# A change to a kernel

A Trainium2 kernel in raw Bass. Each change is traced through the code before it is run; then its result is given, and at the end why.

## The inputs

From the reference program:

~~~python
D_MODEL = 1024
BATCH = 1
SEQ = 128
DEPTH = 2
DEC_BATCH = 1
DEC_SEQ = 512
PAST_LEN = 128
GRID_W = 64
HEAD_DIM = 64
AXIS_DIM = HEAD_DIM // 2
GQA_HEADS = 8
GQA_KV_HEADS = 2
DIFF_HEADS = 4
FOURIER_GROUPS = 4
FOURIER_GROUP_DIM = 128
FOURIER_WIDTH = FOURIER_GROUPS * FOURIER_GROUP_DIM
GQA_WIDTH = GQA_HEADS * HEAD_DIM
GQA_KV_WIDTH = GQA_KV_HEADS * HEAD_DIM
DIFF_QK_WIDTH = DIFF_HEADS * 2 * HEAD_DIM
DIFF_V_WIDTH = DIFF_HEADS * 2 * HEAD_DIM
N_BRANCHES = 3
IN_WIDTH = (FOURIER_WIDTH + GQA_WIDTH + 2 * GQA_KV_WIDTH + 2 * DIFF_QK_WIDTH
            + DIFF_V_WIDTH + N_BRANCHES * D_MODEL)
N_EXPERTS = 16
N_EXPERT_GROUPS = 4
EXPERTS_PER_GROUP = N_EXPERTS // N_EXPERT_GROUPS
TOP_K = 2
D_EXPERT = 256
ROPE_THETA = 10000.0
Q_BLOCK = 128
EPS = 1e-6
kernel_name = 'hybrid_fourier_gqa_diffattn_moe_prefix_dit_step'
F32 = jnp.float32
~~~

The reference program's inputs, by name, type and shape:

~~~text
x_prompt: float32 [1, 128, 1024]
x_sample: float32 [1, 512, 1024]
cache_gqa_k: float32 [1, 2, 128, 2, 64]
cache_gqa_v: float32 [1, 2, 128, 2, 64]
cache_diff_k: float32 [1, 2, 128, 4, 2, 64]
cache_diff_v: float32 [1, 2, 128, 4, 128]
c: float32 [1, 1024]
c_ctx: float32 [1024]
norm1_g: float32 [2, 1024]
w_mod: float32 [2, 1024, 6144]
b_mod: float32 [2, 6144]
w_in: float32 [2, 1024, 5888]
gqa_q_norm: float32 [2, 64]
gqa_k_norm: float32 [2, 64]
diff_lambda: float32 [2, 4, 64]
diff_subln_g: float32 [2, 128]
w_fourier: float32 [2, 512, 1024]
w_gqa_o: float32 [2, 512, 1024]
w_diff_o: float32 [2, 512, 1024]
w_out: float32 [2, 1024, 1024]
norm2_g: float32 [2, 1024]
w_router: float32 [1024, 16]
router_bias: float32 [16]
w_e_gate: float32 [2, 16, 1024, 256]
w_e_up: float32 [2, 16, 1024, 256]
w_e_down: float32 [2, 16, 256, 1024]
final_norm_g: float32 [1024]
~~~

## The kernel

This version passes the check below. Parts that the changes do not touch are left out, as marked.

~~~python
from contextlib import ExitStack
import numpy as np
import concourse.bass as bass
from concourse import mybir
F32 = mybir.dt.float32
F32R = mybir.dt.float32r
ALU = mybir.AluOpType
ACT = mybir.ActivationFunctionType
AX = mybir.AxisListType
P = 128
D = 1024
KD = D // P
DEPTH = 2
N_PROMPT, N_SAMPLE, N_PAST = 128, 512, 128
TOK = N_PROMPT + N_SAMPLE
TT = TOK // P
HALF = TOK // 2
KEYS = N_PAST + N_SAMPLE
HD = 64
QH, KVH, DH = 8, 2, 4
FG, FGD = 4, 128
BW = 512
IN_COLS = 2816
WC = 256
NE, NG, EPG = 16, 4, 4
DE = 256
EPS = 1e-6
NH = 3
CH_QG, CH_KVG, CH_QD, CH_KD, CH_VD, CH_GATE = 2, 4, 5, 7, 9, 11
# ... lines 30 to 32 left out
I32 = mybir.dt.int32
N_OVER = (2 * TOK - NE) // P
# ... lines 35 to 40 stand in the diff
        ctx.enter_context(nc.allow_non_contiguous_dma(reason="small strided loads"))
        base = (nc.sbuf_base + 63) // 64 * 64
        def at(name, shape, off, dt=F32):
            assert name not in names and off % 32 == 0
            names.add(name)
            return nc.alloc_sbuf_tensor_at(name, shape, dt, offset=base + off)
        K = 1024
        x_T = at("x_T", [P, KD, TOK], 0)
# ... lines 49 to 51 left out
        ident = at("ident", [P, P], o)
        ones = at("ones", [P, P], o + 512)
        cond_T = at("cond_T", [P, KD, 2], o + 1024)
        mod_T = [at(f"mod_T{i}", [P, 48, 2], off) for i, off in enumerate((o + 1088, o + 3072))]
# ... lines 56 to 62 left out
        wr = at("wr", [P, (KD + 1) * NE], o + 2304)
        bias_bc = at("bias_bc", [P, NE], o + 3456)
# ... lines 65 to 74 stand in the diff
        def pair(n):
            return psum[:, 2 * (n % 4):2 * (n % 4) + 2, :]
        def flat(n):
            return pair(n).rearrange("p a b -> p (a b)")
        sems = []
        def sem(name):
            s = ctx.enter_context(nc.semaphore(name))
            sems.append(s)
            return s
        h_rows = nc.dram_tensor("h_rows", (SLOTS, D), F32, kind="Internal").ap()
        y_rows = nc.dram_tensor("y_rows", (SLOTS, D), F32, kind="Internal").ap()
        s_small = sem("small_loaded")
        s_store = sem("stores_done")
        s_rows0 = sem("h_rows_cleared")
        n_t, n_h, n_hi, n_lo = (sem(x) for x in ("norm_scaled", "norm_h", "norm_hi", "norm_lo"))
# ... lines 90 to 92 left out
        n1_sq, n1_std, n1_step, n1_bc, n1_rstd = (sem(f"norm1_{x}") for x in ("squares", "std", "step", "spread", "rstd"))
        def modulate_act(act, h, mul, shift, kc):
            act.wait_ge(n_t, kc + 1)
# ... lines 96 to 104 stand in the diff
                if kc >= 1:
                    dve.wait_ge(n_h, 2 * kc)
                    dve.tensor_copy(h_hi[:, kc - 1, :], h[:, (kc - 1) % NH, :]).then_inc(n_hi, 1)
# ... lines 108 to 113 stand in the diff
            pool.wait_ge(n_hi, kc + 1)
            pool.tensor_tensor(h_lo[:, kc, :], h[:, kc % NH, :], h_hi[:, kc, :].bitcast(F32),
                               ALU.subtract).then_inc(n_lo, 1)
# ... lines 117 to 121 left out
        def add_gated(dve, f, src, gate, done):
            parts = ((0, 0, 0, P), (1, 0, P, HALF), (1, 1, 0, HALF))
            for s, hf, c0, c1 in parts:
                xs = x_T[:, f, hf * HALF + c0:hf * HALF + c1]
                ins = dve.scalar_tensor_tensor(out=xs, in0=src[:, hf, c0:c1], scalar=gate[:, f, s:s + 1], in1=xs,
                                               op0=ALU.mult, op1=ALU.add)
            ins.then_inc(done, 1)
        s_xl, s_xt, s_xe, s_c0, s_c1, s_c2, s_c3, s_c4 = (sem(x) for x in (
            "x_loaded", "x_turned", "x_evacuated", "cond_loaded", "cond_sigmoid", "cond_silu", "cond_turned", "cond_kept"))
        x_tok = at("x_tok", [P, TT, D], 20 * K)
# ... lines 132 to 140 stand in the diff
            act.dma_start(cond_r[0:1, :], a["c_ctx"].rearrange("(a n) -> a n", a=1)).then_inc(s_c0, 16)
# ... lines 142 to 184 stand in the diff
            dve.tensor_tensor(rs_diag[:, :, :], ident[:, :].unsqueeze(1).to_broadcast([P, TT, P]),
                              x_rs[:, :].unsqueeze(2).to_broadcast([P, TT, P]), ALU.mult).then_inc(n1_step, 1)
            dve.wait_ge(s_xe, KD)
        MC = 2 * D // 512
        MB2 = 2 * D // P
        wm = [at(f"wm{i}", [P, KD, 512], Z + 56 * K + 16 * K * i) for i in range(3)]
        mod_block = (0, 2, 1, 3)
        mod_rows = at("mod_rows", [P, 2, 512], Z + 104 * K)
        T = Z + 139 * K
# ... lines 194 to 196 left out
        lam_s = at("lam_s", [P, 2], T + 2 * K)
# ... lines 198 to 206 stand in the diff
        m_0, m_c, m_mm, m_ev, m_tr, m_cp, m_done, m_l, m_sg, s_row, s_lay = (sem(x) for x in (
            "cond_pad_cleared", "cond_pad_ready", "mod_product", "mod_evacuated", "mod_turned", "mod_kept", "mod_done", "lambda_step",
            "subln_gain", "gain_rows_loaded", "layer_small_loaded"))
        m_rt = sem("gain_rows_turned")
        M = Z
        raw = [at(f"raw{i}", [P, KD, WC], M + 8 * K * i) for i in range(2)]
        whi = [at(f"whi{i}", [P, KD, WC], M + 16 * K + 8 * K * i, F32R) for i in range(2)]
        wlo = [at(f"wlo{i}", [P, KD, WC], M + 32 * K + 8 * K * i, F32R) for i in range(2)]
# ... lines 215 to 221 left out
        R = M + 63 * K
# ... lines 223 to 234 left out
        rstd_mix = at("rstd_mix", [P, TOK], R + 7680)
        h_mix = at("h_mix", [P, NH, TOK], R)
# ... lines 237 to 266 left out
        w_hi, w_lo = sem("weights_hi"), sem("weights_lo")
# ... lines 268 to 279 left out
        o_full, o_add = sem("w_out_ready"), sem("residual_added")
# ... lines 281 to 303 left out
        att += [("d", h, t) for h in range(DH) for t in range(TT)]
# ... lines 305 to 314 stand in the diff
        def k_slice(i, m, c0, c1):
            kind, h, t = att[i]
            return k_T[HD * m:HD * m + HD, h // 2 if kind == "g" else 2 + h, c0:c1]
# ... lines 318 to 338 left out
        before = at("before", [P, P], Z + 143 * K + 256)
# ... lines 340 to 428 left out
        for layer in range(DEPTH):
            first, last = layer == 0, layer == DEPTH - 1
# ... lines 431 to 436 left out
            with nc.Block() as block:
                @block.sync
                def _(sp):
# ... lines 440 to 443 left out
                    def stream(i):
                        if i >= 2 + ahead:
                            sp.wait_ge(w_lo, i - 1 - ahead)
                        if i < N_WIN:
                            src = w_in[:, :, i * WC:(i + 1) * WC]
                        elif i < N_WIN + 12:
                            m, b = divmod(i - N_WIN, 3)
                            c0 = IN_COLS + b * D + m * WC
                            src = w_in[:, :, c0:c0 + WC]
                        else:
                            m = i - N_WIN - 12
                            src = w_out[:, :, m * WC:(m + 1) * WC]
                        sp.dma_start(raw[i % 2][:, :, :], src).then_inc(w_ld[i % 2], 16)
                    def load_mod0(j):
                        if j >= 3:
                            sp.wait_ge(m_mm, j - 2)
                        c0 = mod_block[j] * 512
# ... lines 461 to 488 left out
                    def load_rest(k):
# ... lines 490 to 496 left out
                        l, c0 = rest_columns(k)
# ... lines 498 to 504 left out
                    for n in range(12):
                        m, b = divmod(n, 3)
                        if n == 0:
                            sp.wait_ge(t_pv, NA)
                            sp.wait_ge(t_o, NA)
                            if first:
                                sp.wait_ge(m2_cp, 3)
                        if n >= 2:
                            sp.wait_ge(g_pfull, 2 * (n - 1))
                        sp.dma_start(pw[n % 2][:, :, :], w_br[b][:, :, m * WC:(m + 1) * WC]).then_inc(p_ld[n % 2], 16)
# ... lines 515 to 520 left out
                    if first:
                        sp.wait_ge(s_rows0, 16)
                @block.gpsimd
                def _(pool):
                    if first:
                        pool.memset(wr[:, KD * NE:(KD + 1) * NE], 0.0)
                        pool.memset(eps[:, :], EPS)
                        pool.memset(cond_pad[:, :, :], 0.0).then_inc(m_0, 1)
                    def lo(i):
# ... lines 530 to 538 stand in the diff
                    for i in range(2, N_WIN + 2):
                        lo(i)
                    for m in range(4):
# ... lines 542 to 544 left out
                        for fc in range(2):
                            pool.wait_ge(g_hi, 2 * m + fc + 1)
                            pool.tensor_tensor(mg_lo[:, 2 * m + fc, :], mg[:, fc, :], mg_hi[:, 2 * m + fc, :].bitcast(F32),
                                               ALU.subtract).then_inc(g_lo, 1)
# ... lines 549 to 551 left out
                def _(act):
                    def hi(i):
                        act.wait_ge(w_ld[i % 2], 16 * (i // 2 + 1 - ahead // 2))
                        act.activation(whi[i % 2][:, :, :], raw[i % 2][:, :, :], ACT.Copy).then_inc(w_hi, 1)
# ... lines 556 to 562 left out
                    def small_loads():
                        act.dma_start(qk_gain[:, 0, :], a["gqa_q_norm"][layer].partition_broadcast(P)).then_inc(s_lay, 16)
                        act.dma_start(qk_gain[:, 1, :], a["gqa_k_norm"][layer].partition_broadcast(P)).then_inc(s_lay, 16)
                        act.dma_start(sub_raw[:, :], a["diff_subln_g"][layer].rearrange("(p a) -> p a", a=1)).then_inc(s_lay, 16)
                        act.dma_start(lam_c[:, :], a["c_lambda"][layer].partition_broadcast(P)).then_inc(s_lay, 16)
# ... lines 568 to 577 stand in the diff
                                act.wait_ge(n1_sq, t)
                            act.activation(x_sq[:, :], x_tok[:, t, :], ACT.Square, accum_out=x_ss[:, t:t + 1]).then_inc(n1_sq, 1)
                        act.wait_ge(n1_sq, TT)
                        act.activation(x_std[:, :], x_ss[:, :], ACT.Sqrt, bias=eps[:, :], scale=1.0 / D).then_inc(n1_std, 1)
                    def keep_rows(j):
                        act.wait_ge(m_mm, j + 1)
                        if j >= 2:
                            act.wait_ge(m_tr, j - 1)
# ... lines 586 to 602 stand in the diff
                    for n, u in enumerate(units):
# ... lines 604 to 607 left out
                        elif u[0] == "ab":
                            act.activation(ab[:, u[1] % 2, :], flat(n)[:, 0:6 * P], ACT.Copy).then_inc(s_free, 1)
# ... lines 610 to 617 left out
                        elif u[0] == "z":
# ... lines 619 to 623 left out
                            if c == CH_KVG:
                                act.activation(v_tok[:, key_tile(t), 0:P], flat(n)[:, P:2 * P], ACT.Copy)
                                act.activation(z_s[:, i % 4, 0:P], flat(n)[:, 0:P], ACT.Copy).then_inc(s_free, 1)
                            elif c >= CH_VD:
                                c0 = P + (c - CH_VD) * WC
                                act.activation(v_tok[:, key_tile(t), c0:c0 + WC], flat(n)[:, 0:WC], ACT.Copy).then_inc(s_free, 1)
                            else:
                                if c in (CH_KD, CH_KD + 1) and t == 0:
                                    c0 = (c - CH_KD) * WC
                                    act.activation(k_out_d[:, c0:c0 + WC], flat(n)[:, 0:WC], ACT.Copy)
                                act.activation(z_s[:, i % 4, :], flat(n)[:, 0:WC], ACT.Copy).then_inc(s_free, 1)
# ... lines 635 to 645 left out
                        else:
                            c, t = u[1:]
                            kt = key_tile(t)
                            src = flat(n)[:, 0:WC].rearrange("p (c k) -> p c k", c=2)
                            if c in (CH_QG, CH_QG + 1, CH_QD, CH_QD + 1):
                                q0 = 2 * (c - CH_QG) if c < CH_QD else 4 + 2 * (c - CH_QD)
                                act.activation(q_T[:, q0:q0 + 2, t * P:(t + 1) * P], src, ACT.Copy,
                                               scale=SCALE).then_inc(s_free, 1)
# ... lines 654 to 662 stand in the diff
                        for m in range(2):
# ... lines 664 to 670 left out
                    def keep_T(i):
                        n, w = (2 if att[i][0] == "g" else 1), keys_of(i)
                        act.wait_ge(t_tr, i + 1)
                        if i == 0:
                            act.wait_ge(w_lo, N_WIN + (1 if first else 2) - ahead)
# ... lines 676 to 684 left out
                    act.wait_ge(t_o, NA)
                    for j in range(TT * DH):
# ... lines 687 to 689 left out
                        act.activation(prob[:, j % 4, 0:P], od[:, t, h, :], ACT.Square,
                                       accum_out=od_ss[:, j:j + 1]).then_inc(d_sq, 1)
                    act.wait_ge(d_1, 1)
                    act.activation(od_r[:, :], od_ss[:, :], ACT.Sqrt).then_inc(d_2, 1)
                    if first:
                        hi(N_WIN + 1)
                    for m in range(4):
                        for b in range(3):
# ... lines 698 to 704 left out
                            if (m, b) == (0, 0):
                                for h in range(DH):
                                    act.wait_ge(d_t, h + 1)
# ... lines 708 to 713 stand in the diff
                            act.wait_ge(g_acc, 4 * (m + 1))
                            act.activation(mg_hi[:, 2 * m + fc, :], mg[:, fc, :], ACT.Copy).then_inc(g_hi, 1)
                    act.wait_ge(g_pfull, 24)
                    for s in range(2):
                        for kc in range(KD):
                            ins = act.activation(diag[:, s, kc, :], ident[:, :], ACT.Copy, scale=shift2[:, kc, s:s + 1])
                    ins.then_inc(c_dg, 1)
                    for f in range(KD):
                        act.wait_ge(o_add, f + 1)
                        act.activation(xm[:, f, 0:P], x_T[:, f, 0:P], ACT.Copy, scale=mul2[:, f, 0:1])
                        act.activation(xm[:, f, P:TOK], x_T[:, f, P:TOK], ACT.Copy, scale=mul2[:, f, 1:2]).then_inc(r_x, 1)
# ... lines 725 to 733 left out
                def _(dve):
                    def scaled_gain(mul, col, g0, k0=0, n=KD):
                        return dve.scalar_tensor_tensor(
                            out=mul[:, k0:k0 + n, :], in0=mods[:, col + k0:col + k0 + n, :], scalar=1.0,
                            in1=gain_T[:, g0 + k0:g0 + k0 + n].unsqueeze(2).to_broadcast([P, n, 2]), op0=ALU.add, op1=ALU.mult)
                    def keep_mods(half):
                        for c in (4 * half, 8 + 4 * half):
# ... lines 741 to 746 stand in the diff
                        dve.wait_ge(m_cp, 4)
                        scaled_gain(mul1, 8, 0, 4, 4).then_inc(m_done, 1)
                    if first:
# ... lines 750 to 755 stand in the diff
                        dve.tensor_copy(bias_T[:, :, :], psum[:, 4, 0:P].rearrange("p (l c) -> p l c", l=DEPTH)[:, :, 16:64]).then_inc(m_cp, 1)
                        dve.wait_ge(m_cp, 2)
                        dve.wait_ge(m_tr, 2)
                        keep_mods(0)
                        dve.wait_ge(m_cp, 3)
# ... lines 761 to 769 stand in the diff
                    dve.tensor_reduce(lam_s[:, :], lam_pr[:, :, :], AX.X, ALU.add).then_inc(m_l, 1)
                    dve.tensor_scalar(sub_gain[:, :], sub_raw[:, :], lam_c[:, 1:2], None, ALU.mult).then_inc(m_sg, 1)
                    dve.wait_ge(m_l, 3)
                    dve.tensor_tensor(lam_d[:, :], lam_e[:, 1:2], lam_e[:, 0:1], ALU.subtract).then_inc(m_l, 1)
                    dve.wait_ge(m_l, 4)
                    dve.tensor_tensor(neg_lam[:, :], lam_d[:, :], lam_c[:, 0:1], ALU.subtract).then_inc(m_l, 1)
# ... lines 776 to 788 left out
                    def step(ins):
                        n_rope[0] += 1
                        ins.then_inc(s_r, 1)
                        dve.wait_ge(s_r, n_rope[0])
                    n_sqrt = 0
                    for i, (c, t) in enumerate(turned):
# ... lines 795 to 841 left out
                        else:
                            dve.tensor_tensor(outs[0], outs[0], tv, ALU.add).then_inc(s_rope, 1)
# ... lines 844 to 849 left out
                    def normalise(i, n_inv):
# ... lines 851 to 854 left out
                        if att[i][0] == "g":
                            for m in range(2):
                                ins = dve.tensor_scalar(prob_of(i, m), prob_of(i, m), small[:, r, 4 + m:5 + m], None, ALU.mult)
                            ins.then_inc(t_p, 1)
# ... lines 859 to 861 left out
                        dve.wait_ge(t_l, n_inv + 2)
# ... lines 863 to 868 stand in the diff
                            dve.wait_ge(s_store, 16 * 4)
                        dve.wait_ge(t_pv, i + 1)
                        if kind == "g":
# ... lines 872 to 885 stand in the diff
                            keep_o(i - 4)
                        if i < NA:
                            maxima(i)
                        if 1 <= i < NA + 1:
                            n_inv = normalise(i - 1, n_inv)
                    if first:
                        dve.wait_ge(t_o, NA)
                    scaled_gain(mul2, 32, 8).then_inc(m2_cp, 1)
                    if first:
# ... lines 895 to 903 stand in the diff
                    dve.reciprocal(od_ss[:, :], od_r[:, :]).then_inc(d_1, 1)
                    dve.wait_ge(d_1, 2)
                    for h in range(DH):
                        rs = od_ss[:, :].rearrange("p (t h) -> p t h", h=DH)[:, :, h]
                        dve.tensor_tensor(od[:, :, h, :], od[:, :, h, :], rs.unsqueeze(2).to_broadcast([P, TT, P]),
                                          ALU.mult).then_inc(d_3, 1)
                    n_acc = 0
                    for m in range(4):
                        for b in range(3):
                            for fc in range(2):
                                g = 6 * m + 2 * b + fc
                                if g == 0:
                                    dve.wait_ge(d_t, DH)
                                dve.wait_ge(g_sig, g + 1)
                                dve.wait_ge(g_pfull, g + 1)
                                src = pair(2 + g % 2)[:, :, 0:HALF]
# ... lines 920 to 926 left out
                                dve.tensor_tensor(dst.rearrange("p (a b) -> p a b", a=2), src, sg, ALU.mult).then_inc(g_pfree, 1)
                                if b > 0:
                                    dve.wait_ge(g_pfree, g + 1)
                                    dve.tensor_tensor(mg[:, fc, :], mg[:, fc, :], mg_t[:, :], ALU.add).then_inc(g_acc, 1)
# ... lines 931 to 936 stand in the diff
                    dve.wait_ge(c_sw, 1)
                    dve.tensor_reduce(swr[:, :, :], sw[:, :, :, :], AX.X, ALU.add).then_inc(c_sw, 1)
                    for f in range(KD):
# ... lines 940 to 944 left out
                        dve.tensor_tensor(sq2[:, f % 2, :], x_T[:, f, :], x_T[:, f, :], ALU.mult).then_inc(r_q, 1)
                        if f == 0:
                            dve.memset(top2[:, TT * NE:(TT + 1) * NE], 0.0)
                        if f == KD - 2:
                            dve.wait_ge(c_pe, 1)
                            dve.tensor_copy(crow[:, 0, :], psum[:, 7, 0:NE])
                            dve.tensor_copy(crow[:, 1:TT, :], psum[:, 7, NE:2 * NE].unsqueeze(1).to_broadcast([P, TT - 1, NE])).then_inc(c_sw, 1)
                @block.tensor
                def _(pe):
                    def turn_mod(j):
                        pe.wait_ge(m_ev, j + 1)
# ... lines 956 to 962 stand in the diff
                        if j >= 2:
# ... lines 964 to 970 stand in the diff
                        setup_pe(pe)
# ... lines 972 to 982 stand in the diff
                        for kc in range(KD):
                            if waits is not None:
                                pe.wait_ge(waits, kc + 1)
                            cs = slice(fc * P, (fc + 1) * P)
                            mm = mm_split(pe, [dst[:, 0, 0:HALF], dst[:, 1, 0:HALF]],
                                          whi[i % 2][:, kc, cs], wlo[i % 2][:, kc, cs],
                                          [mv_hi[:, kc, 0:HALF], mv_hi[:, kc, HALF:TOK]],
# ... lines 990 to 999 stand in the diff
                                          [h_hi[:, kc, 0:HALF], h_hi[:, kc, HALF:TOK]],
# ... lines 1001 to 1003 left out
                    if first:
# ... lines 1005 to 1078 left out
                    def turn(i):
# ... lines 1080 to 1082 left out
                        for m in range(2 if att[i][0] == "g" else 1):
                            for j in range(len(key_tiles(att[i][2]))):
                                mm = pe.transpose(turned_probs[:, m, j * P:(j + 1) * P], prob_of(i, m)[:, j * P:(j + 1) * P],
                                                  ident[:, :])
# ... lines 1087 to 1093 stand in the diff
                        kind, h, t = att[i]
                        tiles = key_tiles(t)
# ... lines 1096 to 1100 left out
                        for j, kt in enumerate(tiles):
# ... lines 1102 to 1105 left out
                                    mm = pe.matmul(psum[HD * m:HD * m + HD, 7, 384:512], v_tok[:, kt, v0:v0 + HD],
                                                   prob_T[i % 2][:, m, j, :], start=st, stop=sp_)
# ... lines 1108 to 1120 stand in the diff
                    for i in range(NA + 3):
                        if i < NA:
                            scores(i)
                        if 2 <= i < NA + 2:
# ... lines 1125 to 1127 left out
                    def turn_diff():
# ... lines 1129 to 1137 left out
                        pe.wait_ge(d_k, DH)
                    pe.wait_ge(t_exp, 2 * NA)
                    pe.wait_ge(t_pt, NA)
                    pe.wait_ge(t_o, NA)
                    if first:
                        turn_rest().then_inc(t_pv, 1)
                    pe.wait_ge(m2_cp, 3 if first else 1)
# ... lines 1145 to 1167 left out
                    def route_sums(f):
                        pe.wait_ge(r_x, f + 1)
                        pe.wait_ge(r_q, f + 1)
                        for q in range(4):
                            c0, w = ((0, 3 * P), (3 * P, 2 * P))[q // 2]
                            st = ones[:, 0:32] if q % 2 else wr[:, f * NE:f * NE + 32]
                            mv = sq2[:, f % 2, c0:c0 + w] if q % 2 else xm[:, f, c0:c0 + w]
# ... lines 1175 to 1180 stand in the diff
                        if f == 1:
# ... lines 1182 to 1202 left out
                def _(sp):
                    src = {"g": a["w_e_gate"][layer], "u": a["w_e_up"][layer], "d": a["w_e_down"][layer]}
# ... lines 1205 to 1395 left out
                def _(dve):
# ... lines 1397 to 1469 left out
                    for t in range(TT):
                        ins = dve.tensor_scalar(pick[:, t, :], iota_1[:, :], key_0[:, t:t + 1], None, ALU.is_equal)
# ... lines 1472 to 1494 left out
                    def lo(i, r):
                        n = "gu".index(r)
                        dve.wait_ge(x_hi[r], i + 1)
                        if i >= 2:
                            dve.wait_ge(x_gu, i - 1)
                        dve.tensor_tensor(gu_lo[i % 2][:, n, :, :], gu_raw[i % 2][:, n, :, :],
                                          gu_hi[i % 2][:, n, :, :].bitcast(F32), ALU.subtract).then_inc(x_lo[r], 1)
# ... lines 1502 to 1544 left out
                    for t in range(TT + 4):
# ... lines 1546 to 1552 left out
                        if 1 <= t < TT + 1:
                            dve.wait_ge(m_zt, t)
                            s, cols = int(t > 1), slice((t - 1) * P, t * P)
                            for f in range(KD):
                                ins = dve.scalar_tensor_tensor(
# ... lines 1558 to 1689 left out
def constants():
# ... lines 1691 to 1697 stand in the diff
    c["c_route"] = np.concatenate([(e[None, :] < e[:, None]).astype(f).ravel(), NE - 1.0 - e, e * 1.0,
                                   np.arange(N_OVER) * 1.0, np.arange(1, TT) * P + 0.5]).astype(f)
    c["c_zero"] = np.zeros((P, D), f)
    c["c_iota"] = np.arange(1, P + 1).astype(f)
    c["c_before"] = np.triu(np.ones((P, P), f), 1)
# ... lines 1703 to 1746 left out
~~~

## The check

Each version is built for the chip and then run in the instruction-level simulator with its race detector on. The run must end, and the outputs must be finite and agree with the reference within bounds. A version can fail by a data race, a semaphore race, a deadlock, NaN or inf, wrong values, a read of memory that it has not written, or a refusal by the build. The simulator fills memory that was never written with NaN and refuses most reads of bytes that still belong to an earlier tile.

## Change 1, to the kernel above

~~~diff
--- before.py
+++ after.py
@@ -35,6 +35,8 @@
 N_TILES = NE + N_OVER
 SLOTS = N_TILES * P
 OVER_SKIP = 64
+GROUP = 10
+PAD = 2 * GROUP - 2
 def build(nc, a, debug=None):
     names = set()
     with ExitStack() as ctx:
@@ -65,10 +67,10 @@
         tie = at("tie", [P, 4, 4], o + 3520)
         small = at("small_stats", [P, 6, 8], o + 2880)
         eps = at("eps", [P, 1], o + 1664)
-        od_ss_row = at("od_ss_and_row_sum", [P, TT * DH + 2], o + 3584)
-        od_ss, row_sum = od_ss_row[:, 0:TT * DH], od_ss_row[:, TT * DH:TT * DH + 2]
-        od_r = at("od_r", [P, TT * DH], o + 3680)
-        Z = o + 3776
+        od_ss_row = at("od_ss_and_row_sum", [P, TT * DH + 2 * GROUP], o + 3584)
+        od_ss, row_sum = od_ss_row[:, 0:TT * DH], od_ss_row[:, TT * DH:TT * DH + 2 * GROUP]
+        od_r = at("od_r", [P, TT * DH], o + 3744)
+        Z = o + 3840
         Z = (Z + 63) // 64 * 64
         LIMIT = nc.sbuf_usable_end - base
         psum = ctx.enter_context(nc.psum_tensor("psum", [P, 8, 512], F32))
@@ -96,9 +98,9 @@
             for s, (c0, c1) in enumerate(((0, N_PROMPT), (N_PROMPT, TOK))):
                 act.activation(h[:, kc % NH, c0:c1], h[:, kc % NH, c0:c1], ACT.Identity,
                                bias=shift[:, kc, s:s + 1], scale=mul[:, kc, s:s + 1]).then_inc(n_h, 1)
-        def modulate_dve(dve, h, rstd, second_half):
+        def modulate_dve(dve, h, rstd, second_half, first_lo):
             for kc in range(KD + 1):
-                if kc < KD:
+                if kc < KD and not (kc == 0 and second_half is not None):
                     if kc >= NH:
                         dve.wait_ge(n_lo, kc - NH + 1)
                     dve.tensor_tensor(h[:, kc % NH, :], x_T[:, kc, :], rstd[:, :], ALU.mult).then_inc(n_t, 1)
@@ -108,6 +110,8 @@
                 if kc == 1:
                     dve.wait_ge(n_hi, 1)
                     dve.tensor_tensor(h_lo[:, 0, :], h[:, 0, :], h_hi[:, 0, :].bitcast(F32), ALU.subtract).then_inc(n_lo, 1)
+                    if second_half is not None:
+                        first_lo(dve, 1)
                 if kc == 4 and second_half is not None:
                     second_half()
         def modulate_pool(pool, h, kc):
@@ -132,9 +136,9 @@
         cond_r = at("cond_r", [2, D], 40 * K)
         cond_s = at("cond_s", [2, D], 44 * K)
         cond_u = at("cond_u", [2, D], 48 * K)
-        s_k = sem("setup_small_loaded")
+        s_k, s_rt, s_id = sem("setup_small_loaded"), sem("router_loaded"), sem("ident_loaded")
         def setup_sp(sp):
-            sp.dma_start(ident[:, :], a["c_ident"]).then_inc(s_xl, 16)
+            sp.dma_start(ident[:, :], a["c_ident"]).then_inc(s_id, 16)
             sp.dma_start(x_tok[:, 0, :], a["x_prompt"][0]).then_inc(s_xl, 16)
             sp.dma_start(x_tok[:, 1:TT, :], a["x_sample"][0].rearrange("(t p) d -> p t d", p=P)).then_inc(s_xl, 16)
         def setup_act_loads(act):
@@ -142,43 +146,43 @@
             act.dma_start(cond_r[1:2, :], a["c"]).then_inc(s_c0, 16)
             act.dma_start(ones[:, :], a["c_ones"]).then_inc(s_k, 16)
             act.dma_start(row_sum[:, :], a["c_row_sum"]).then_inc(s_k, 16)
-            act.dma_start(wr[:, 0:KD * NE].rearrange("p (k e) -> p k e", e=NE), a["w_router"].rearrange("(k p) e -> p k e", p=P)).then_inc(s_k, 16)
-            act.dma_start(bias_bc[:, :], a["router_bias"].partition_broadcast(P)).then_inc(s_k, 16)
-            act.dma_start(tie[:, :, :], a["c_tie"].partition_broadcast(P)).then_inc(s_k, 16)
+        def router_loads(act):
+            act.dma_start(wr[:, 0:KD * NE].rearrange("p (k e) -> p k e", e=NE), a["w_router"].rearrange("(k p) e -> p k e", p=P)).then_inc(s_rt, 16)
+            act.dma_start(bias_bc[:, :], a["router_bias"].partition_broadcast(P)).then_inc(s_rt, 16)
+            act.dma_start(tie[:, :, :], a["c_tie"].partition_broadcast(P)).then_inc(s_rt, 16)
         def setup_act(act):
             act.wait_ge(s_c0, 32)
             act.activation(cond_s[:, :], cond_r[:, :], ACT.Sigmoid).then_inc(s_c1, 1)
         def setup_pe(pe):
-            pe.wait_ge(s_xl, 48)
+            pe.wait_ge(s_id, 16)
+            pe.wait_ge(s_c2, 1)
+            for c in range(KD):
+                mm = pe.transpose(flat(3)[:, 2 * c:2 * c + 2], cond_u[:, c * P:(c + 1) * P], ident[0:2, 0:2])
+            mm.then_inc(s_c3, 1)
+            pe.wait_ge(s_xl, 32)
             for kc in range(KD):
                 if kc >= 3:
                     pe.wait_ge(s_xe, kc - 2)
                 for t in range(TT):
                     mm = pe.transpose(flat(kc % 3)[:, t * P:(t + 1) * P], x_tok[:, t, kc * P:(kc + 1) * P], ident[:, :])
                 mm.then_inc(s_xt, 1)
-                if kc == 4:
-                    pe.wait_ge(s_c2, 1)
-                    for c in range(KD):
-                        mm = pe.transpose(flat(3)[:, 2 * c:2 * c + 2], cond_u[:, c * P:(c + 1) * P], ident[0:2, 0:2])
-                    mm.then_inc(s_c3, 1)
         def spread_rstd(pe):
             pe.wait_ge(s_c4, 1)
-            pe.wait_ge(s_k, 16 * 5)
+            pe.wait_ge(s_k, 16 * 2)
             pe.wait_ge(n1_step, 2)
             pe.matmul(psum[:, 6, :], ones[:, :], rs_diag[:, 0:4, :].rearrange("p t c -> p (t c)"), start=True, stop=True)
             pe.matmul(psum[:, 7, 0:P], ones[:, :], rs_diag[:, 4, :], start=True, stop=True).then_inc(n1_bc, 1)
         def setup_dve(dve):
             dve.wait_ge(s_c1, 1)
             dve.tensor_tensor(cond_u[:, :], cond_r[:, :], cond_s[:, :], ALU.mult).then_inc(s_c2, 1)
+            dve.wait_ge(s_c3, 1)
+            dve.tensor_copy(cond_T[:, :, :], flat(3)[:, 0:2 * KD].rearrange("p (k s) -> p k s", s=2)).then_inc(s_c4, 1)
+            dve.wait_ge(m_0, 1)
+            dve.wait_ge(s_c4, 1)
+            dve.tensor_copy(cond_pad[:, :, PAD:PAD + 2], cond_T[:, :, :]).then_inc(m_c, 1)
             for kc in range(KD):
                 dve.wait_ge(s_xt, kc + 1)
                 dve.tensor_copy(x_T[:, kc, :], flat(kc % 3)[:, 0:TOK]).then_inc(s_xe, 1)
-                if kc == 5:
-                    dve.wait_ge(s_c3, 1)
-                    dve.tensor_copy(cond_T[:, :, :], flat(3)[:, 0:2 * KD].rearrange("p (k s) -> p k s", s=2)).then_inc(s_c4, 1)
-                    dve.wait_ge(m_0, 1)
-                    dve.wait_ge(s_c4, 1)
-                    dve.tensor_copy(cond_pad[:, :, 0:2], cond_T[:, :, :]).then_inc(m_c, 1)
             dve.wait_ge(n1_std, 1)
             dve.reciprocal(x_rs[:, :], x_std[:, :]).then_inc(n1_step, 1)
             dve.wait_ge(n1_step, 1)
@@ -198,9 +202,9 @@
         lam_e = at("lam_e", [P, 2], T + 2 * K + 32)
         lam_d = at("lam_d", [P, 1], T + 2 * K + 64)
         sub_raw = at("sub_raw", [P, 1], T + 2 * K + 96)
-        cond_pad = at("cond_pad", [P, KD, 32], Z + 54 * K)
-        bias_T = at("bias_T", [P, DEPTH, 48], Z + 55 * K)
-        gain_1 = at("gain_next", [P, 16], Z + 55 * K + 512)
+        cond_pad = at("cond_pad", [P, KD, PAD + 32], Z + 54 * K)
+        bias_T = at("bias_T", [P, DEPTH, 48], Z + 55 * K + 576)
+        gain_1 = at("gain_next", [P, 16], Z + 55 * K + 960)
         mod_rows2 = at("mod_rows2", [P, WC], Z + 53 * K)
         m2_ld, m2_cp = [sem(f"wmod_rest_loaded{i}") for i in range(3)], sem("mod_rest_kept")
         m_ld = [sem(f"wmod_loaded{i}") for i in range(4)]
@@ -305,10 +309,13 @@
         NA = len(att)
         N_REST = 4 * D // WC
         N_UNITS = N_REST + 6 * D // WC
-        assert N_UNITS == NA
+        assert N_UNITS == NA and NA % GROUP == 0
         wm_rest = [at(f"wm_rest{i}", [P, KD, WC], Z + off * K) for i, off in enumerate((8, 16, 32))]
         def rest_columns(k):
             return (0, 2 * D + k * WC) if k < N_REST else (1, (k - N_REST) * WC)
+        def group_parts(k0):
+            split = min(max(N_REST - k0, 0), GROUP)
+            return [(u0, u1) for u0, u1 in ((0, split), (split, GROUP)) if u1 > u0]
         def q_slice(i, m):
             kind, h, t = att[i]
             return q_T[HD * m:HD * m + HD, h if kind == "g" else 4 + h, t * P:(t + 1) * P]
@@ -530,9 +537,6 @@
                         pool.wait_ge(w_hi, i + 1 - ahead)
                         pool.tensor_tensor(wlo[i % 2][:, :, :], raw[i % 2][:, :, :], whi[i % 2][:, :, :].bitcast(F32),
                                            ALU.subtract).then_inc(w_lo, 1)
-                    if first:
-                        lo(0)
-                        lo(1)
                     pool.wait_ge(n_lo, 1)
                     for kc in range(1, KD):
                         modulate_pool(pool, h_mix, kc)
@@ -568,10 +572,8 @@
                         act.dma_start(lam_in[:, :, :, :].rearrange("p a b d -> p (a b) d"),
                                       a["diff_lambda"][layer].partition_broadcast(P)).then_inc(s_lay, 16)
                     if first:
-                        small_loads()
-                    if first:
                         setup_act(act)
-                        act.wait_ge(s_xl, 48)
+                        act.wait_ge(s_xl, 32)
                         act.wait_ge(m_0, 1)
                         for t in range(TT):
                             if t >= 1:
@@ -586,17 +588,20 @@
                         act.activation(mod_rows[:, j % 2, :], psum[:, j if j < 2 else 6, :], ACT.Copy).then_inc(m_ev, 1)
                     if first:
                         keep_rows(0)
+                        keep_rows(1)
                         hi(0)
-                        keep_rows(1)
                         hi(1)
                     for kc in range(KD):
+                        if first and kc == 0:
+                            act.wait_ge(m_done, 1)
                         if first and kc == 4:
                             keep_rows(2)
                             keep_rows(3)
                             act.wait_ge(m_done, 2)
                         modulate_act(act, h_mix, mul1, shift1, kc)
-                    if not first:
-                        small_loads()
+                    if first:
+                        router_loads(act)
+                    small_loads()
                     act.wait_ge(m_l, 2)
                     act.activation(lam_e[:, :], lam_s[:, :], ACT.Exp).then_inc(m_l, 1)
                     n_sqrt = 0
@@ -654,9 +659,6 @@
                             else:
                                 k0 = 0 if c == CH_KVG else 2 + 2 * (c - CH_KD)
                                 act.activation(k_T[:, k0:k0 + 2, kt * P:(kt + 1) * P], src, ACT.Copy).then_inc(s_free, 1)
-                    if first:
-                        act.dma_start(h_rows.rearrange("(t p) d -> p t d", p=P),
-                                      a["c_zero"].unsqueeze(1).to_broadcast([P, N_TILES, D])).then_inc(s_rows0, 16)
                     def exps(i):
                         if i >= 3:
                             act.wait_ge(t_tr, i - 2)
@@ -708,6 +710,9 @@
                                     act.wait_ge(m_sg, 1)
                                     act.activation(q_T[:, 4 + h, :], flat(h % 2)[:, 0:TOK], ACT.Copy,
                                                    scale=sub_gain[:, 0:1]).then_inc(d_k, 1)
+                            if first and (m, b) == (0, 2):
+                                act.dma_start(h_rows.rearrange("(t p) d -> p t d", p=P),
+                                              a["c_zero"].unsqueeze(1).to_broadcast([P, N_TILES, D])).then_inc(s_rows0, 16)
                             if N_WIN + 3 * m + b + 2 < N_STREAM:
                                 hi(N_WIN + 3 * m + b + 2)
                         for fc in range(2):
@@ -741,6 +746,9 @@
                             ins = dve.tensor_tensor(mods[:, c:c + 4, :], psum[:, 5 + 2 * half, 2 * c:2 * c + 8].rearrange("p (c s) -> p c s", s=2),
                                                     bias_T[:, 0, c:c + 4].unsqueeze(2).to_broadcast([P, 4, 2]), ALU.add)
                         ins.then_inc(m_cp, 1)
+                    def first_lo(dve, i):
+                        dve.wait_ge(w_hi, i + 1)
+                        dve.tensor_tensor(wlo[i][:, :, :], raw[i][:, :, :], whi[i][:, :, :].bitcast(F32), ALU.subtract).then_inc(w_lo, 1)
                     def second_half():
                         dve.wait_ge(m_tr, MC)
                         keep_mods(1)
@@ -750,6 +758,9 @@
                         setup_dve(dve)
                         dve.wait_ge(n1_bc, 1)
                         dve.tensor_copy(rstd_mix[:, :], flat(3)[:, 0:TOK]).then_inc(n1_rstd, 1)
+                        first_lo(dve, 0)
+                        dve.wait_ge(n1_rstd, 1)
+                        dve.tensor_tensor(h_mix[:, 0, :], x_T[:, 0, :], rstd_mix[:, :], ALU.mult).then_inc(n_t, 1)
                         dve.wait_ge(m_rt, 1)
                         dve.tensor_copy(gain_T[:, :], psum[:, 4, 0:16]).then_inc(m_cp, 1)
                         dve.tensor_copy(gain_1[:, :], psum[:, 4, 64:80])
@@ -761,9 +772,7 @@
                         scaled_gain(mul1, 8, 0, 0, 4).then_inc(m_done, 1)
                     else:
                         scaled_gain(mul1, 8, 0).then_inc(m_done, 1)
-                    if first:
-                        dve.wait_ge(n1_rstd, 1)
-                    modulate_dve(dve, h_mix, rstd_mix, second_half if first else None)
+                    modulate_dve(dve, h_mix, rstd_mix, second_half if first else None, first_lo)
                     dve.wait_ge(s_lay, 16 * 5)
                     dve.tensor_tensor(lam_pr[:, :, :], lam_in[:, :, 0, :], lam_in[:, :, 1, :], ALU.mult).then_inc(m_l, 1)
                     dve.wait_ge(m_l, 1)
@@ -863,6 +872,15 @@
                         dve.scalar_tensor_tensor(out=prob_of(i, 0), in0=prob_of(i, 1), scalar=small[:, r, 6:7],
                                                  in1=prob_of(i, 0), op0=ALU.mult, op1=ALU.add).then_inc(t_p, 1)
                         return n_inv + 2
+                    def keep_group(k0):
+                        src = psum[:, 7, 256:256 + 4 * GROUP].rearrange("p (q u s) -> p u q s", q=2, s=2)
+                        for u0, u1 in group_parts(k0):
+                            l, c0 = rest_columns(k0 + u0)
+                            c1 = c0 // P + 2 * (u1 - u0)
+                            ins = dve.tensor_tensor(mod_T[l][:, c0 // P:c1, :].rearrange("p (u q) s -> p u q s", q=2), src[:, u0:u1, :, :],
+                                                    bias_T[:, l, c0 // P:c1].rearrange("p (u q) -> p u q", q=2).unsqueeze(3)
+                                                    .to_broadcast([P, u1 - u0, 2, 2]), ALU.add)
+                        return ins
                     def keep_o(i):
                         kind, h, t = att[i]
                         if att[i] == ("d", 0, 0):
@@ -872,14 +890,12 @@
                             ins = dve.tensor_copy(q_T[:, h, t * P:(t + 1) * P], psum[:, 7, 384:512])
                         else:
                             ins = dve.tensor_scalar(od[:, t, h, :], psum[:, 7, 384:512], small[:, i % 6, 4:5], None, ALU.mult)
-                        if first and i >= 1:
-                            l, c0 = rest_columns(i - 1)
-                            c = c0 // P
-                            src = psum[:, 7, 256:260].rearrange("p (c s) -> p c s", s=2)
-                            ins = dve.tensor_tensor(mod_T[l][:, c:c + 2, :], src,
-                                                    bias_T[:, l, c:c + 2].unsqueeze(2).to_broadcast([P, 2, 2]), ALU.add)
-                        if first:
+                        if first and i >= 1 and i % GROUP == 0:
+                            ins = keep_group(i - GROUP)
+                        if first and i % GROUP == 0:
                             ins = dve.tensor_copy(mod_rows2[:, :], psum[:, 7, 0:WC])
+                        elif first:
+                            ins = dve.tensor_tensor(mod_rows2[:, :], mod_rows2[:, :], psum[:, 7, 0:WC], ALU.add)
                         ins.then_inc(t_o, 1)
                     for i in range(NA + 4):
                         if i >= 4:
@@ -895,9 +911,7 @@
                         dve.wait_ge(m2_cp, 1)
                         dve.tensor_copy(gain_T[:, :], gain_1[:, :]).then_inc(m2_cp, 1)
                         dve.wait_ge(t_pv, NA + 1)
-                        l, c0 = rest_columns(NA - 1)
-                        dve.tensor_tensor(mod_T[l][:, c0 // P:c0 // P + 2, :], psum[:, 7, 256:260].rearrange("p (c s) -> p c s", s=2),
-                                          bias_T[:, l, c0 // P:c0 // P + 2].unsqueeze(2).to_broadcast([P, 2, 2]), ALU.add).then_inc(m2_cp, 1)
+                        keep_group(NA - GROUP).then_inc(m2_cp, 1)
                     dve.wait_ge(d_sq, TT * DH)
                     dve.tensor_scalar(od_ss[:, :], od_ss[:, :], 1.0 / (2 * HD), EPS, ALU.mult, ALU.add).then_inc(d_1, 1)
                     dve.wait_ge(d_2, 1)
@@ -931,6 +945,8 @@
                                     n_acc += 1
                                     dve.wait_ge(g_acc, n_acc)
                     dve.wait_ge(g_pfree, 24)
+                    if first:
+                        dve.wait_ge(s_rt, 16 * 3)
                     dve.tensor_tensor(sw[:, :, :, :], shift2.rearrange("p k s -> p s k").unsqueeze(2).to_broadcast([P, 2, NE, KD]),
                                       wr[:, 0:KD * NE].rearrange("p (k e) -> p e k", e=NE).unsqueeze(1).to_broadcast([P, 2, NE, KD]),
                                       ALU.mult).then_inc(c_sw, 1)
@@ -956,7 +972,7 @@
                         for q in range(4):
                             c = 4 * mod_block[j] + q
                             mm = pe.matmul(psum[:, 5 if j < 2 else 7, 2 * c:2 * c + 2], mod_rows[:, j % 2, q * P:(q + 1) * P],
-                                           row_sum[:, :], start=True, stop=True)
+                                           row_sum[:, 0:2], start=True, stop=True)
                         mm.then_inc(m_tr, 1)
                     def mod_product(j):
                         pe.wait_ge(m_ld[j], 16)
@@ -964,7 +980,7 @@
                             pe.wait_ge(m_ev, j)
                         for kc in range(KD):
                             q = kc % 4
-                            mm = pe.matmul(psum[32 * q:32 * q + 32, j if j < 2 else 6, :], cond_pad[:, kc, :], wm[j % 3][:, kc, :],
+                            mm = pe.matmul(psum[32 * q:32 * q + 32, j if j < 2 else 6, :], cond_pad[:, kc, PAD:PAD + 32], wm[j % 3][:, kc, :],
                                            start=(kc < 4), stop=(kc >= 4))
                         mm.then_inc(m_mm, 1)
                     if first:
@@ -972,11 +988,11 @@
                         pe.wait_ge(m_c, 1)
                         pe.wait_ge(s_xe, KD)
                         mod_product(0)
+                        mod_product(1)
                         spread_rstd(pe)
                         pe.wait_ge(s_row, 16 * 3 * DEPTH)
                         pe.transpose(psum[:, 4, 0:P], row_in[:, :], ident[:, :]).then_inc(m_rt, 1)
                         turn_mod(0)
-                        mod_product(1)
                         turn_mod(1)
                     pe.wait_ge(m_done, 1)
                     def feature_major(dst, i, fc, mv_hi, mv_lo, waits=None):
@@ -990,10 +1006,12 @@
                                           [mv_lo[:, kc, 0:HALF], mv_lo[:, kc, HALF:TOK]], kc == 0, kc == KD - 1)
                         return mm
                     if first:
-                        pe.wait_ge(w_lo, 2)
+                        pe.wait_ge(w_lo, 1)
                     def project(kc, groups):
                         pe.wait_ge(n_lo, kc + 1)
                         for g in groups:
+                            if first and kc == 0 and g == 2:
+                                pe.wait_ge(w_lo, 2)
                             cs = slice(g % 2 * P, (g % 2 + 1) * P)
                             mm = mm_split(pe, [pair(g)[:, 0, 0:HALF], pair(g)[:, 1, 0:HALF]],
                                           whi[g // 2][:, kc, cs], wlo[g // 2][:, kc, cs],
@@ -1087,7 +1105,8 @@
                         mm.then_inc(t_tr, 1)
                     def turn_rest():
                         for q in range(2):
-                            mm = pe.matmul(psum[:, 7, 256 + 2 * q:258 + 2 * q], mod_rows2[:, q * P:(q + 1) * P],
+                            c0 = 256 + 2 * GROUP * q
+                            mm = pe.matmul(psum[:, 7, c0:c0 + 2 * GROUP], mod_rows2[:, q * P:(q + 1) * P],
                                            row_sum[:, :], start=True, stop=True)
                         return mm
                     def values(i):
@@ -1108,13 +1127,14 @@
                             else:
                                 mm = pe.matmul(psum[:, 7, 384:512], prob_T[i % 2][:, 0, j, :],
                                                v_tok[:, kt, P + h * P:P + (h + 1) * P], start=st, stop=sp_)
-                        if first and i >= 1:
-                            mm = turn_rest()
                         if first:
+                            j = i % GROUP
+                            if i >= 1 and j == 0:
+                                turn_rest()
                             pe.wait_ge(m2_ld[i % 3], 16 * (i // 3 + 1))
                             for kc in range(KD):
                                 q = kc % 4
-                                mm = pe.matmul(psum[32 * q:32 * q + 32, 7, 0:WC], cond_pad[:, kc, :],
+                                mm = pe.matmul(psum[32 * q:32 * q + 32, 7, 0:WC], cond_pad[:, kc, PAD - 2 * j:PAD - 2 * j + 32],
                                                wm_rest[i % 3][:, kc, :], start=(kc < 4), stop=(kc >= 4))
                         mm.then_inc(t_pv, 1)
                     pe.wait_ge(s_free, len(units))
@@ -1175,6 +1195,8 @@
                             mm = pe.matmul(psum[32 * q:32 * q + 32, 6, 0:w], st, mv, start=(f == 0), stop=(f == KD - 1))
                         mm.then_inc(r_lg, 1)
                     pe.wait_ge(g_sig, 23)
+                    if first:
+                        pe.wait_ge(s_rt, 16 * 3)
                     for f in range(KD):
                         i = N_WIN + 12 + f // 2
                         pe.wait_ge(w_lo, i + 1 - ahead)
@@ -1691,7 +1713,7 @@
     f = np.float32
     c = {"c_ident": np.eye(P, dtype=f), "c_ones": np.ones((P, P), f)}
     j = np.arange(4)
-    c["c_row_sum"] = np.array([[float(p % 32 == s) for s in range(2)] for p in range(P)], f)
+    c["c_row_sum"] = np.array([[float(p % 32 == s) for s in range(2 * GROUP)] for p in range(P)], f)
     c["c_tie"] = np.where(j[None, :] < j[:, None], f(0), np.finfo(f).tiny).astype(f)
     init = [0.8 - 0.6 * np.exp(-0.3 * l) for l in range(DEPTH)]
     e = np.arange(NE)
~~~

### Trace

1. Hunks in order.
- Constants: GROUP = 10, PAD = 18.
- `od_ss_row` grows to 40 columns, `od_r` moves to o + 3744, Z to o + 3840.
- `modulate_dve` skips its kc 0 multiply in layer 0 and calls `first_lo(dve, 1)`.
- Setup: `ident` goes on `s_id`; router loads go on `s_rt`; the cond transposes (bank 6) move ahead of the x transposes.
- `cond_pad` gets 50 columns; `bias_T` and `gain_next` move.
- `group_parts` is new. Pool loses `lo(0)` and `lo(1)`.
- ACT: `small_loads` moves later, `keep_rows(1)` precedes `hi(0)`, `m_done` is waited, and the `h_rows` clear moves.
- DVE: `first_lo`, `keep_group`, an accumulating `mod_rows2`, and `s_rt` waits (also on PE).
- PE: `mod_product(1)` moves before `spread_rstd`; `turn_rest` widens to 20 columns and runs every ten units.
- `c_row_sum` gets 20 columns.

2. Addresses. `od_ss_row` is 160 bytes, o+3584 to o+3744. `od_r` takes 80, to o+3824, below Z. `cond_pad` is 8·50·4 = 1600 bytes, Z+54K to Z+55K+576. `bias_T` takes 384, to Z+55K+960; `gain_next` takes 64, to Z+56K, where `wm0` begins. All offsets keep the 32-byte assert. Z grows by 64 bytes, and the total cannot be formed from the printed lines. Whether an unprinted buffer occupies Z+55K+576 to Z+56K is also not visible.

3. `h_mix` as printed, R = M + 63K, would lie in `wm0` (Z+56K to Z+72K), which `load_mod0(3)` refills while the first four chunks of `h_mix` are live. The passing version would already race there, so lines 215 to 221 presumably rebind M. No verdict can rest on that offset. What is new is that `h_mix[:, 0, :]` is written after `n1_bc` instead of after `m_done`. By then PE has finished both first products and read `rs_diag`, because MATMULs complete in program order.

4. Setup deadlock? DVE waits `s_c1` and makes `cond_u`; PE waits `s_id` 16 and `s_c2`, transposes, and increments `s_c3`; DVE copies `cond_T`, waits `m_0` and `s_c4`, then fills `cond_pad[:, :, 18:20]`. Pool reaches `m_0` with no wait before it. PE's next wait, `s_xl` 32, matches the two remaining loads, as does ACT's. DVE's `ident` read for `rs_diag` follows `s_c3`, which follows PE's `s_id` wait. The chain has no cycle.

5. `mod_product(1)` early: it writes bank 1 after `pe.wait_ge(s_xe, KD)`, so the x transposes in pair 0 are evacuated. ACT reads bank 0 meanwhile, a different bank. `keep_rows(1)` needs `m_mm` 2, which now needs nothing from `spread_rstd`. `hi(0)` follows, then DVE's `first_lo(dve, 0)` passes `w_hi` 1. `spread_rstd` needs `n1_step` 2, which precedes `first_lo` on DVE. `row_sum` is covered by `s_k` 32 before `turn_mod(0)`.

6. Does ACT modulate chunk 0 with unwritten `mul1`? `n_t` reaches 1 early now, but `act.wait_ge(m_done, 1)` stands at kc 0, and that increment comes after DVE's `m_cp` 3 wait covering the shifts. DVE itself waits `n1_rstd` before reading `rstd_mix`.

7. `w_lo` has two producers. DVE gives 1 and 2; Pool's `lo(2)` gives 3. Pool first waits `n_hi` up to 8, and DVE issues those copies after `first_lo(dve, 1)` on a FIFO engine. So no Pool increment can fill in for a DVE one. `first_lo(dve, 1)` waits `w_hi` 2, and `hi(1)` precedes ACT's modulation, so no cycle forms. PE takes `w_lo` 1, then `w_lo` 2 at kc 0, g 2; the order of g in the unprinted calls is the only unseen part. Layer 1 passes None and never enters these branches.

8. Moved loads. `s_lay` collects five DMAs after `modulate_act`; DVE's wait for 80 stands after `modulate_dve`, which needs none of them. `s_rt` gets 48: DVE waits before reading `wr` in `sw`, PE before `route_sums`. `wr[:, 128:144]` is still Pool's memset, ahead of `m_0`. `tie` and `bias_bc` readers are in unprinted lines, in the later block; DVE has taken the full 48 by then. The `h_rows` clear still gives the 16 that SP waits for at the block's end.

9. Grouped units by hand. Unit 0: j = 0, slice 18:50, cond in rows 0 and 1 of each quadrant. Unit 5: slice 8:40, rows 10 and 11. Unit 9: slice 0:32, rows 18 and 19. Other rows are exact zeros from the memset. `start=(kc < 4)` clears bank × quadrant bits for each q, and kc + 4 adds. By the Trainium skill's PSUM page only bits clear, so finished columns 256:296 and 384:512 keep their data.

10. Is `mod_rows2` read stale? `keep_o(i)` adds onto what `keep_o(i - 1)` wrote, and the Trainium skill's Vector engine page says program order alone does not make that safe. Here DVE waits `t_pv` i + 1. In the passing code `values(i)` read `mod_rows2` written by `keep_o(i - 1)`, so its unprinted waits must include `t_o` i. DVE to PE to DVE is then ordered by semaphores.

11. Transposition. At i = 10, `turn_rest` reads units 0 to 9, then unit 10's product lands in columns 0:256. DVE waits `t_pv` 11, runs `keep_group(0)`, then overwrites `mod_rows2`. `row_sum[p, s]` is 1 for p % 32 = s, so output column 256 + 20q + 2u + s holds chunk q of unit u, as `(q u s)` reads it. Only one tensor input of each DVE op is in PSUM.

12. `group_parts`: k0 = 0 gives (0, 10); k0 = 10 gives (0, 6) and (6, 10), the second at layer 1 column 0; k0 = 20 and 30 give (0, 10). The last group is turned after `t_o` NA and kept after `t_pv` NA + 1, raising `m2_cp` to 3 as PE expects. `mul2` needs chunks 32 to 39, units 8 to 11, kept by i = 20, long before `scaled_gain(mul2, 32, 8)`, which follows `dve.wait_ge(t_o, NA)`.

13. No fault follows from the printed lines. The riskiest access is the in-place `mod_rows2` add, closed by `dve.wait_ge(t_pv, i + 1)` with PE's wait on the previous `t_o`. Residual risk lies in unseen neighbours of the moved buffers and of the early `h_mix` write. The forecast is a pass.

Verdict before the run: it passes the check (chance of passing: 80 in 100).

### Result

The version passed the check. It also gave the right result on a Trainium2 chip.

## Why change 1 passed

A near version failed with a semaphore race:

~~~text
SemaphoreRace: PE (I-2635) waits for semaphore $112 x_loaded >= 16, which can be met by SP (I-222) (incremented it to 16) and also by SP (I-224) (incremented it to 48): on hardware the wait may pass after either.
~~~

From that version to this one (the hunks that bear on the fault; 6 others are left out):

~~~diff
--- before.py
+++ after.py
@@ -137,7 +137,7 @@
         cond_s = at("cond_s", [2, D], 44 * K)
         cond_u = at("cond_u", [2, D], 48 * K)
-        s_k, s_rt = sem("setup_small_loaded"), sem("router_loaded")
+        s_k, s_rt, s_id = sem("setup_small_loaded"), sem("router_loaded"), sem("ident_loaded")
         def setup_sp(sp):
-            sp.dma_start(ident[:, :], a["c_ident"]).then_inc(s_xl, 16)
+            sp.dma_start(ident[:, :], a["c_ident"]).then_inc(s_id, 16)
             sp.dma_start(x_tok[:, 0, :], a["x_prompt"][0]).then_inc(s_xl, 16)
             sp.dma_start(x_tok[:, 1:TT, :], a["x_sample"][0].rearrange("(t p) d -> p t d", p=P)).then_inc(s_xl, 16)
@@ -155,10 +155,10 @@
             act.activation(cond_s[:, :], cond_r[:, :], ACT.Sigmoid).then_inc(s_c1, 1)
         def setup_pe(pe):
-            pe.wait_ge(s_xl, 16)
+            pe.wait_ge(s_id, 16)
             pe.wait_ge(s_c2, 1)
             for c in range(KD):
                 mm = pe.transpose(flat(3)[:, 2 * c:2 * c + 2], cond_u[:, c * P:(c + 1) * P], ident[0:2, 0:2])
             mm.then_inc(s_c3, 1)
-            pe.wait_ge(s_xl, 48)
+            pe.wait_ge(s_xl, 32)
             for kc in range(KD):
                 if kc >= 3:
@@ -574,5 +574,5 @@
                     if first:
                         setup_act(act)
-                        act.wait_ge(s_xl, 48)
+                        act.wait_ge(s_xl, 32)
                         act.wait_ge(m_0, 1)
                         for t in range(TT):
~~~

The weakest place is the early start of the condition transposes: PE needs `ident` before `x_tok` has arrived. The code closes it by giving that load its own counter: `sp.dma_start(ident[:, :], a["c_ident"]).then_inc(s_id, 16)`, waited on with `pe.wait_ge(s_id, 16)`. Only that DMA raises `s_id`, so 16 means all of `ident` has landed. The two `x_tok` loads remain on `s_xl`, and both PE and ACT wait for their full sum, 32.

The near version kept three loads on `x_loaded` (16 + 16 + 16 = 48), and PE waited for 16. The message names this: the wait "can be met by SP (I-222) (incremented it to 16) and also by SP (I-224) (incremented it to 48)". I-222 is likely the `ident` load and I-224 the last `x_tok` load.

The rule is in the message and in the Trainium skill's page "DMA: Bandwidth & Descriptors": two DMAs in flight on one semaphore can fill each other's count, because their engines finish independently. PE could then transpose with a partly landed `ident`. The original kernel also shared `s_xl`, but waited only for 48, the total, which no partial set of loads can reach.

The trace in hindsight. Step 4 decided it: it traces `s_id` 16 and matches `s_xl` 32 to "the two remaining loads". It treats the place as a deadlock question and does not say why a separate semaphore is needed, so the race the near version met is closed without being named.

Step 3 rests on left-out lines about where `h_mix` lies, step 7 partly on unseen calls of `project`, step 8 on unseen readers of `tie` and `bias_bc`, and step 10 infers PE's wait on `t_o`. The simulator run reports no race there for this build. The chip run shows a right result, but does not prove each ordering.

To carry over. When a wait is moved ahead of some of the DMA loads that share its semaphore, check that each increment its threshold does not count is ordered after the wait or after the increments it counts; otherwise the load awaited early needs such an order or its own semaphore.
